# A change to a kernel

A Trainium2 kernel in Tile. Each change is traced through the code before it is run; then its result is given, and at the end why.

## The inputs

From the reference program:

~~~python
D_MODEL = 4096
BATCH = 1
SEQ = 256
DEPTH = 1
MIX_WIDTH = D_MODEL
NSA_WIDTH = D_MODEL // 2
GM_WIDTH = D_MODEL // 4
MEM_WIDTH = D_MODEL // 4
DH = 128
N_HEADS_NSA = NSA_WIDTH // DH
HEADS_PER_GROUP = 4
N_KV = N_HEADS_NSA // HEADS_PER_GROUP
KV_WIDTH = N_KV * DH
N_BRANCH = 3
CMP_LEN = 32
CMP_STRIDE = 16
SLC_BLOCK = 64
SLC_RATIO = SLC_BLOCK // CMP_STRIDE
TOP_N = 16
WINDOW = 512
Q_BLOCK = 128
CHUNK = 128
GM_GROUPS = 4
GM_DG = GM_WIDTH // GM_GROUPS
MEM_LEN = 256
MEM_HEADS = 4
MEM_DH = MEM_WIDTH // MEM_HEADS
LN_EPS = 1e-5
SPLIT_SIZES = (NSA_WIDTH,
               KV_WIDTH, KV_WIDTH,
               KV_WIDTH, KV_WIDTH,
               KV_WIDTH, KV_WIDTH,
               N_HEADS_NSA * N_BRANCH,
               NSA_WIDTH,
               GM_WIDTH, GM_WIDTH, GM_WIDTH,
               MEM_WIDTH, MEM_WIDTH)
IN_WIDTH = 2 * NSA_WIDTH + 6 * KV_WIDTH + N_HEADS_NSA * N_BRANCH + 3 * GM_WIDTH + 2 * MEM_WIDTH
_first_inputs = setup_inputs
~~~

The reference program's inputs, by name, type and shape:

~~~text
x: float32 [1, 256, 4096]
mem: float32 [1, 256, 4096]
w_in: float32 [4096, 12336]
w_cmp_k1: float32 [4096, 128]
w_cmp_k2: float32 [128, 128]
w_cmp_v1: float32 [4096, 128]
w_cmp_v2: float32 [128, 128]
pe_cmp_k: float32 [32, 128]
pe_cmp_v: float32 [32, 128]
gm_ln_g: float32 [1024]
gm_ln_b: float32 [1024]
w_spatial: float32 [4, 128, 128]
b_spatial: float32 [4, 128]
w_mem_kv: float32 [4096, 2048]
w_out: float32 [4096, 4096]
ln_g: float32 [4096]
ln_b: float32 [4096]
~~~

## The kernel

This version passes the check below. Parts that the changes do not touch are left out, as marked.

~~~python
import heapq
from contextlib import ExitStack
import concourse.bass as bass
import concourse.tile as tile
from concourse import mybir
from concourse.masks import make_identity
from concourse._compat import with_exitstack
F32 = mybir.dt.float32
F32R = mybir.dt.float32r
AF = mybir.ActivationFunctionType
OP = mybir.AluOpType
AX = mybir.AxisListType
P = 128
D_MODEL = 4096
SEQ = 256
NT = SEQ // P
KT = D_MODEL // P
DH = 128
HEADS = 16
HG = 4
KV = 4
N_CMP = 15
CMP_STRIDE = 16
CMP_LEN = 32
GM_GROUPS = 4
LN_EPS = 1e-5
ALPHA = 2.0 ** 0.25
SCALE = DH ** -0.5
MSCALE = 256 ** -0.5
FAR = 1e30
# ... lines 31 to 34 left out
def slope(h):
    return 2.0 ** (-8.0 * (h + 1) / HEADS)
def bcast_rows(ap, n):
    return bass.AP(tensor=ap.tensor, offset=ap.offset, ap=[[0, P], [1, n]])
@with_exitstack
def decoder_layer(ctx: ExitStack, tc: tile.TileContext, x, mem, w_in, w_cmp_k1, w_cmp_k2, w_cmp_v1,
                  w_cmp_v2, pe_cmp_k, pe_cmp_v, gm_ln_g, gm_ln_b, w_spatial, b_spatial, w_mem_kv,
                  w_out, ln_g, ln_b, out):
    nc = tc.nc
    x2, mem2, out2 = x[0], mem[0], out[0]
    const = ctx.enter_context(tc.tile_pool(name="const", bufs=1))
    pages = ctx.enter_context(tc.tile_pool(name="pages", bufs=18))
    wp = ctx.enter_context(tc.tile_pool(name="wp", bufs=3))
    work = ctx.enter_context(tc.tile_pool(name="work", bufs=2))
    psum = ctx.enter_context(tc.tile_pool(name="psum", bufs=4, space=bass.MemoryType.PSUM))
    ctx.enter_context(tc.manual_schedule())
    def page(dtype, name):
        return pages.tile([P, 2048], dtype, name=name, tag="pg")
    def side_bank(name):
        return psum.tile([P, 512], F32, name=name, tag="sd", bufs=4)
    queue, seq, now = [], [0], [0]
# ... lines 56 to 68 stand in the diff
        while queue and queue[0][0] <= now[0]:
            ready, s, cost, fn = heapq.heappop(queue)
            if cost and spent and spent + cost > BUDGET:
                kept.append((ready, s, cost, fn))
                continue
            spent += cost
            fn()
        for k in kept:
            heapq.heappush(queue, k)
    ident = const.tile([P, P], F32, name="ident")
    make_identity(nc, ident)
    eps = const.tile([P, 1], F32, name="eps")
    nc.gpsimd.memset(eps, LN_EPS)
    dist = const.tile([P, SEQ], F32, name="dist")
    nc.gpsimd.iota(dist, pattern=[[-1, SEQ]], base=P, channel_multiplier=1,
                   allow_small_or_imprecise_dtypes=True)
    nc.gpsimd.affine_select(dist, dist, pattern=[[-1, SEQ]], base=P, channel_multiplier=1,
                            compare_op=OP.is_ge, fill=FAR)
    distc = const.tile([P, NT, N_CMP], F32, name="distc")
    nc.gpsimd.iota(distc, pattern=[[P, NT], [-CMP_STRIDE, N_CMP]], base=1 - CMP_LEN,
                   channel_multiplier=1, allow_small_or_imprecise_dtypes=True)
    nc.gpsimd.affine_select(distc, distc, pattern=[[P, NT], [-CMP_STRIDE, N_CMP]], base=1 - CMP_LEN,
                            channel_multiplier=1, compare_op=OP.is_ge, fill=FAR)
    maskc = const.tile([P, NT, N_CMP], F32, name="maskc")
    nc.gpsimd.memset(maskc, 1.0)
    nc.gpsimd.affine_select(maskc, maskc, pattern=[[P, NT], [-CMP_STRIDE, N_CMP]], base=1 - CMP_LEN,
                            channel_multiplier=1, compare_op=OP.is_ge, fill=0.0)
    alibic = const.tile([P, NT, HEADS, N_CMP], F32, name="alibic")
# ... lines 97 to 102 stand in the diff
    wsT = const.tile([P, GM_GROUPS, P], F32, name="wsT")
    bT = const.tile([P, GM_GROUPS], F32, name="bT")
# ... lines 105 to 121 stand in the diff
            nc.tensor.transpose(ps[:, 32:32 + CMP_LEN], pe[:CMP_LEN, 1, :DH], ident[:CMP_LEN, :CMP_LEN])
            nc.tensor.transpose(ps[:, 64:64 + GM_GROUPS], pe[:GM_GROUPS, 0, DH:2 * DH],
                                ident[:GM_GROUPS, :GM_GROUPS])
            later(lambda: (nc.vector.tensor_copy(peT.rearrange("p a l -> p (a l)"), ps[:, 0:64]),
                           nc.vector.tensor_copy(bT, ps[:, 64:64 + GM_GROUPS])))
        def t2():
            ps = side_bank("ps_ws")
# ... lines 129 to 144 stand in the diff
            for b in range(2):
                for t in range(NT):
                    c = (2 * i + b) * P
                    nc.tensor.transpose(ps[:, b * SEQ + t * P:b * SEQ + (t + 1) * P],
                                        nat[:, t, c:c + P], ident)
            pb = ps.rearrange("p (b t) -> p b t", b=2)
            def evac():
                split_from(pb, pv[:, 2 * i:2 * i + 2, 0, :], pv[:, 2 * i:2 * i + 2, 1, :])
            if steps_between:
                later(evac)
            else:
                evac()
# ... lines 157 to 164 stand in the diff
            self.order, self.done, self.name = order, done, name
            self.acc = None
    chunks = []
    memp = [None] * 8
    xp = [None] * 8
    yp = {}
    def x_op(kt, part, t, src):
        return src[kt // 4][:, ((kt % 4) * 2 + part) * SEQ + t * P:((kt % 4) * 2 + part) * SEQ + (t + 1) * P]
    natural = list(range(KT))
    def add(w, col, width, src, done, name, order=natural):
        chunks.append(Chunk(w, col, width, src, order, done, name))
    def to_nat(c, fn=None, name="nat"):
        t = work.tile([P, NT, 512], F32, name=name, tag="nat")
        for i in range(NT):
            if fn:
                fn(t[:, i, :], c.acc[i], i)
# ... lines 181 to 183 left out
    def nat_to_T(nat, evac, name):
        def half(i):
            ps = side_bank(name)
            for b in range(2):
                for t in range(NT):
                    c = (2 * i + b) * P
                    nc.tensor.transpose(ps[:, b * SEQ + t * P:b * SEQ + (t + 1) * P], nat[:, t, c:c + P], ident)
            later(lambda: evac(i, ps))
# ... lines 192 to 194 left out
    def done_km(j):
        def f(c):
            nat = to_nat(c)
            if j == 0:
                kmT[0] = page(F32, "kmT")
            kv = kmT[0].rearrange("p (b t) -> p b t", b=8)
            nat_to_T(nat, lambda i, ps: nc.vector.tensor_copy(
                kv[:, 4 * j + 2 * i:4 * j + 2 * i + 2, :], ps.rearrange("p (b t) -> p b t", b=2)), "ps_km")
        return f
    def done_vm(j):
        def f(c):
            if j == 0:
                vm[0] = page(F32, "vm")
            v = vm[0].rearrange("p (t n) -> p t n", t=NT)
            for i in range(NT):
                nc.scalar.activation(v[:, i, j * 512:(j + 1) * 512], c.acc[i], AF.Copy)
        return f
    def silu_nat(c, name):
        t = work.tile([P, NT, 512], F32, name=name, tag="nat")
# ... lines 214 to 223 left out
        def f(c):
            if j == 0:
                zmT[0] = page(F32, "zmT").rearrange("p (j b t) -> p j b t", j=2, b=4)
            nat_to_T(silu_nat(c, "zm"), half_T(zmT[0][:, j], "zm"), "ps_zm")
        return f
    def y_page(first, name):
        pg = page(F32R, name)
        yp[first // 4] = pg
        return pg.rearrange("p (b s t) -> p b s t", b=4, s=2)
    def gated(ps, z, dst, lo_dst, name):
        y = work.tile([P, 512], F32, name=name, tag="y")
        nc.vector.tensor_tensor(y.rearrange("p (b t) -> p b t", b=z.shape[1]), ps, z, op=OP.mult)
        yv = y.rearrange("p (b t) -> p b t", b=z.shape[1])
        later(lambda: split_from(yv, dst, lo_dst))
    def done_qm(j):
        def f(c):
            if j == 0:
                qmT[0] = page(F32, "qmT").rearrange("p (j b t) -> p j b t", j=2, b=4)
            def scaled(o, a, i):
                nc.scalar.activation(o, a, AF.Copy, scale=MSCALE)
            nat_to_T(to_nat(c, scaled, "qm"), half_T(qmT[0][:, j], "qm"), "ps_qm")
            later(lambda: mem_attention(j), 4, 0.0)
        return f
    def mem_attention(j):
        kv = kmT[0].rearrange("p (b t) -> p b t", b=8)
        vv = vm[0].rearrange("p (t n) -> p t n", t=NT)
        yv = y_page(24 + 4 * j, f"y_mem{j}")
        prob, pT, ops = {}, {}, []
        def scores(t):
            ps = side_bank("ps_ms")
            for hh in range(2):
                for b in range(2):
                    blk = 2 * hh + b
                    nc.tensor.matmul(ps[:, hh * SEQ:(hh + 1) * SEQ], qmT[0][:, j, blk, t * P:(t + 1) * P],
                                     kv[:, 4 * j + blk, :], start=(b == 0), stop=(b == 1))
            def soft():
# ... lines 260 to 276 stand in the diff
            for m in range(2):
                for t in range(NT):
                    nc.tensor.transpose(ps[:, m * SEQ + t * P:m * SEQ + (t + 1) * P],
                                        prob[t][:, hh * SEQ + m * P:hh * SEQ + (m + 1) * P], ident)
            pt = work.tile([P, 512], F32, name="pTm", tag="pT", bufs=3)
            pT[hh] = pt
            later(lambda: nc.scalar.activation(pt, ps, AF.Copy))
        def pv(hh):
            ps = side_bank("ps_mo")
            for b in range(2):
                for m in range(2):
                    n = ((2 * j + hh) * 2 + b) * P
                    nc.tensor.matmul(ps[:, b * SEQ:(b + 1) * SEQ], vv[:, m, n:n + P],
                                     pT[hh][:, m * SEQ:(m + 1) * SEQ], start=(m == 0), stop=(m == 1))
# ... lines 291 to 296 stand in the diff
            nat = to_nat(c)
            pg = page(F32, f"blk{which}").rearrange("p (a g t) -> p a g t", a=2, g=KV)
            def evac(i, ps):
                for a in range(2):
                    pe = peT[:, which, a * CMP_STRIDE:(a + 1) * CMP_STRIDE]
                    nc.vector.tensor_tensor(
                        pg[:, a, 2 * i:2 * i + 2, :].rearrange("p g (j l) -> p (g j) l", l=CMP_STRIDE),
                        ps.rearrange("p (j l) -> p j l", l=CMP_STRIDE),
                        pe[:, None, :].to_broadcast([P, 32, CMP_STRIDE]), op=OP.add)
            nat_to_T(nat, evac, "ps_c")
            later(lambda: compress(which, pg), 4)
        return f
    def compress(which, pg):
        w1d = (w_cmp_k1, w_cmp_v1)[which]
# ... lines 311 to 328 stand in the diff
            nc.scalar.activation(t[:, 0, :], acc[0][:, :n], AF.Copy)
            nc.vector.tensor_tensor(t[:, 1, :], t[:, 0, :], t[:, 0, :], op=OP.mult)
            nc.vector.tensor_tensor(t[:, 2, :], t[:, 1, :], t[:, 0, :], op=OP.mult)
            nc.vector.scalar_tensor_tensor(t[:, 3, :], t[:, 2, :], GELU_A, t[:, 0, :], op0=OP.mult, op1=OP.add)
            nc.scalar.activation(t[:, 4, :], t[:, 3, :], AF.Tanh, scale=GELU_C)
        def gelu2():
            nc.vector.tensor_scalar(t[:, 1, :], t[:, 4, :], 1.0, 0.5, op0=OP.add, op1=OP.mult)
            nc.vector.tensor_tensor(t[:, 5, :], t[:, 1, :], t[:, 0, :], op=OP.mult)
        def second():
            ps = side_bank("ps_c2")
            if which == 0:
                nc.tensor.matmul(ps[:, :n], w2[:, 0, :], t[:, 5, :], start=True, stop=True)
                later(lambda: nc.vector.tensor_copy(kcT.rearrange("p g j -> p (g j)"), ps[:, :n]))
            else:
                for g in range(KV):
                    nc.tensor.matmul(ps[:N_CMP, g * DH:(g + 1) * DH], t[:, 5, g * N_CMP:(g + 1) * N_CMP],
# ... lines 345 to 350 left out
    kswT, vsw = [None], [None]
    def done_k(br):
        def f(c):
            if br == 0:
                kswT[0] = page(F32, "kswT").rearrange("p (g r t) -> p g r t", g=KV, r=2)
            nat = to_nat(c)
            def evac(i, ps):
                nc.scalar.activation(kswT[0][:, 2 * i:2 * i + 2, br, :], ps.rearrange("p (g t) -> p g t", g=2),
                                     AF.Copy)
            nat_to_T(nat, evac, "ps_k")
        return f
    def done_v(br, lo, hi, src=0):
        def f(c):
            if vsw[0] is None:
                vsw[0] = page(F32, "vsw").rearrange("p (r t n) -> p r t n", r=2, t=NT)
            for i in range(NT):
                nc.scalar.activation(vsw[0][:, br, i, lo:hi], c.acc[i][:, src:src + hi - lo], AF.Copy)
        return f
    def done_vg(c):
        done_v(1, 280, 512)(c)
        for i in range(NT):
            nc.scalar.activation(gates[:, i, :], c.acc[i][:, 232:280], AF.Sigmoid)
    zq = {}
    def done_zn(g):
        def f(c):
            zq[g] = page(F32, f"zq{g}").rearrange("p (a h t) -> p a h t", a=2, h=HG)
            nat_to_T(silu_nat(c, "zn"), half_T(zq[g][:, 0], "zn"), "ps_zn")
        return f
    def done_q(g):
        def f(c):
            def scaled(o, a, i):
                nc.scalar.activation(o, a, AF.Copy, scale=SCALE)
            nat_to_T(to_nat(c, scaled, "q"), half_T(zq[g][:, 1], "q"), "ps_q")
            later(lambda: nsa(g), 4)
        return f
# ... lines 386 to 484 stand in the diff
            if j == 0:
                vraw[0] = page(F32, "vraw").rearrange("p (t n) -> p t n", t=NT)
                gmst[0] = const.tile([P, NT, 2, 6], F32, name="gmst")
            for i in range(NT):
                nc.scalar.activation(vraw[0][:, i, j * 512:(j + 1) * 512], c.acc[i], AF.Copy)
                nc.vector.bn_stats(gmst[0][:, i, j, :], c.acc[i])
            if j == 1:
                gm_norm()
        return f
    def gm_norm():
        gb = [work.tile([P, 2, 512], F32, name=n, tag="nat") for n in ("gmg", "gmb")]
        gv = [t.rearrange("p a n -> p (a n)") for t in gb]
        nc.sync.dma_start(gv[0], bcast_rows(gm_ln_g, 1024))
        nc.sync.dma_start(gv[1], bcast_rows(gm_ln_b, 1024))
        mv = const.tile([P, NT, 4], F32, name="gmmv")
# ... lines 500 to 506 left out
        def norm(i):
# ... lines 508 to 526 left out
        items = [(0, stats), (0, lambda: None), (0, stats2), (0, lambda: norm(0)), (0, lambda: norm(1))]
# ... lines 528 to 531 left out
    def done_zg(j):
        def f(c):
            z = silu_nat(c, "zg")
            for i in range(NT):
                s = svb[0][:, i, j * 512:(j + 1) * 512]
                nc.vector.tensor_tensor(s, s, z[:, i, :], op=OP.mult)
        return f
    def done_u(j):
        def f(c):
            nat = work.tile([P, NT, 512], F32, name="yg", tag="nat")
            for i in range(NT):
                nc.vector.tensor_tensor(nat[:, i, :], c.acc[i], svb[0][:, i, j * 512:(j + 1) * 512], op=OP.mult)
            yv = y_page(16 + 4 * j, f"y_gm{j}")
            def evac(i, ps):
                split_from(ps.rearrange("p (b t) -> p b t", b=2), yv[:, 2 * i:2 * i + 2, 0, :],
# ... lines 547 to 593 stand in the diff
        add(w_mem_kv, 1024 + 512 * j, 512, memp, done_vm(j), f"vm{j}")
    for j in range(2):
        add(w_in, O_ZM + 512 * j, 512, xp, done_zm(j), f"zm{j}")
    for j in range(2):
        add(w_in, O_QM + 512 * j, 512, xp, done_qm(j), f"qm{j}")
    add(w_in, O_KC, 512, xp, done_cmp(0), "kc")
    add(w_in, O_VC, 512, xp, done_cmp(1), "vc")
    add(w_in, O_KS, 512, xp, done_k(0), "ks")
    add(w_in, O_VS, 512, xp, done_v(0, 0, 512), "vs")
    add(w_in, O_KW, 512, xp, done_k(1), "kw")
    add(w_in, O_VW, 280, xp, done_v(1, 0, 280), "vw")
    add(w_in, O_VW + 280, 280, xp, done_vg, "vg")
    for g in range(KV):
        add(w_in, O_ZN + 512 * g, 512, xp, done_zn(g), f"zn{g}")
        add(w_in, O_Q + 512 * g, 512, xp, done_q(g), f"q{g}")
    for j in range(2):
        add(w_in, O_V + 512 * j, 512, xp, done_gv(j), f"gv{j}")
    for j in range(2):
        add(w_in, O_ZG + 512 * j, 512, xp, done_zg(j), f"zg{j}")
    for j in range(2):
        add(w_in, O_U + 512 * j, 512, xp, done_u(j), f"u{j}")
    y_order = list(range(24, 32)) + list(range(0, 16)) + list(range(16, 24))
# ... lines 616 to 674 stand in the diff
        products(i, 1)
        if i < 16 and i % 2 == 0 and i // 2 + 1 < 8:
            g = i // 2 + 1
            memp[g] = page(F32R, f"mem{g}")
            transposed_group(mnat[g], memp[g], "ps_m", False)
        if i == 17:
            build_alibic()
            load_small()
        if c.name == "vm1" and k % 4 == 0:
            g = k // 4
            xp[g] = page(F32R, f"x{g}")
# ... lines 686 to 697 stand in the diff
def kernel(**inputs):
    import numpy as _np
    import concourse.bacc as _bacc
    import concourse.tile as _tile
    from concourse import mybir as _mybir
    from concourse.bass_utils import run_bass_kernel_spmd as _run
    nc = _bacc.Bacc("TRN2", target_bir_lowering=False, num_devices=1, dynamic_dma_scratch_size=1024)
    arrays, args = {}, []
    for name in _INS:
        a = _np.ascontiguousarray(inputs[name])
        arrays[f"in_{name}_dram"] = a
        args.append(nc.dram_tensor(f"in_{name}_dram", a.shape, _mybir.dt.from_np(a.dtype), kind="ExternalInput").ap())
    for i, (shape, dtype) in enumerate(_OUTS):
        dt = _mybir.dt.from_np(_np.dtype(dtype))
        args.append(nc.dram_tensor(f"out_{i}_dram", shape, dt, kind="ExternalOutput").ap())
# ... lines 713 to 716 left out
~~~

## The check

Each version is built for the chip and then run in the instruction-level simulator with its race detector on. The run must end, and the outputs must be finite and agree with the reference within bounds. A version can fail by a data race, a semaphore race, a deadlock, NaN or inf, wrong values, a read of memory that it has not written, or a refusal by the build. The simulator fills memory that was never written with NaN and refuses most reads of bytes that still belong to an earlier tile. Tile gives a tile its slot at its first write; tiles of one tag take their slots in the order in which the code first writes them, while other ready work may be reordered; a deadlock over slots is found when the kernel is built. The race detector takes semaphore waits and drains, with what follows from them, as order. Queue order serves between TensorE's matmuls and transposes, except in the row-tile case below; on another engine it does not order a compute instruction's write after an earlier compute instruction's read, whatever the distance. It also counts as data races, when nothing orders them, two engines on one PSUM bank and 32-partition quadrant, reads included; two matmuls from different row tiles of one tiling mode into one bank and quadrant; and two Pool instructions in which different Q7 cores both read or both write the same 16 partitions, the cores being counted from each operand's start partition. A wait on an engine's compute instruction covers its earlier compute instructions. Most reads of SBUF or PSUM bytes last written under another tensor's name are refused, padding included.

## Change 1, to the kernel above

~~~diff
--- before.py
+++ after.py
@@ -56,13 +56,13 @@
     def later(fn, delay=1, cost=0.0):
         seq[0] += 1
         heapq.heappush(queue, (now[0] + delay, seq[0], cost, fn))
-    def chain(items, delay=1):
-        items = list(items)
+    def chain(items):
+        items = [it if len(it) == 3 else (1,) + it for it in items]
         def go(i):
-            items[i][1]()
+            items[i][2]()
             if i + 1 < len(items):
-                later(lambda: go(i + 1), delay, items[i + 1][0])
-        later(lambda: go(0), delay, items[0][0])
+                later(lambda: go(i + 1), *items[i + 1][:2])
+        later(lambda: go(0), *items[0][:2])
     BUDGET = 1.1
     def run_side():
         spent, kept = 0.0, []
@@ -97,6 +97,11 @@
     def build_alibic():
         for h in range(HEADS):
             nc.vector.tensor_scalar_mul(alibic[:, :, h, :], distc, -slope(h))
+    fst = const.tile([P, NT, 8, 6], F32, name="fst")
+    lnc = const.tile([P, NT, 35], F32R, name="lnc")
+    mv = const.tile([P, NT, 5], F32, name="mv")
+    nc.gpsimd.memset(lnc.bitcast(F32), 0.0)
+    nc.gpsimd.memset(lnc[:, :, 2:35:32].bitcast(F32), 1.0)
     gates = const.tile([P, NT, HEADS * 3], F32, name="gates")
     kcT = const.tile([P, KV, N_CMP], F32, name="kcT")
     vcn = const.tile([N_CMP, KV, DH], F32, name="vcn")
@@ -105,17 +110,16 @@
     peT = const.tile([P, 2, CMP_LEN], F32, name="peT")
     w2 = const.tile([P, 2, DH], F32, name="w2")
     def load_small():
-        nc.sync.dma_start(w2[:, 0, :], w_cmp_k2)
-        nc.sync.dma_start(w2[:, 1, :], w_cmp_v2)
         pe = work.tile([P, 2, 512], F32, name="pe", tag="nat")
-        nc.sync.dma_start(pe[:CMP_LEN, 0, :DH], pe_cmp_k)
-        nc.sync.dma_start(pe[:CMP_LEN, 1, :DH], pe_cmp_v)
-        nc.sync.dma_start(pe[:GM_GROUPS, 0, DH:2 * DH], b_spatial)
         ws = work.tile([P, 2, 512], F32, name="ws", tag="nat")
         wsv = ws[:, 0, :].rearrange("p (g s) -> p g s", g=GM_GROUPS)
-        nc.sync.dma_start(wsv, w_spatial.rearrange("g t s -> t g s"))
-        nc.gpsimd.affine_select(wsv, wsv, pattern=[[0, GM_GROUPS], [-1, P]], base=0,
-                                channel_multiplier=1, compare_op=OP.is_ge, fill=0.0)
+        for k, (dst, src) in enumerate((
+                (w2[:, 0, :], w_cmp_k2), (w2[:, 1, :], w_cmp_v2), (pe[:CMP_LEN, 0, :DH], pe_cmp_k),
+                (pe[:CMP_LEN, 1, :DH], pe_cmp_v), (pe[:GM_GROUPS, 0, DH:2 * DH], b_spatial),
+                (wsv, w_spatial.rearrange("g t s -> t g s")))):
+            later(lambda dst=dst, src=src: nc.sync.dma_start(dst, src), k + 1)
+        later(lambda: nc.gpsimd.affine_select(wsv, wsv, pattern=[[0, GM_GROUPS], [-1, P]], base=0,
+                                              channel_multiplier=1, compare_op=OP.is_ge, fill=0.0), 8)
         def t1():
             ps = side_bank("ps_small")
             nc.tensor.transpose(ps[:, 0:CMP_LEN], pe[:CMP_LEN, 0, :DH], ident[:CMP_LEN, :CMP_LEN])
@@ -129,16 +133,19 @@
             for g in range(GM_GROUPS):
                 nc.tensor.transpose(ps[:, g * P:(g + 1) * P], wsv[:, g, :], ident)
             later(lambda: nc.scalar.activation(wsT.rearrange("p g t -> p (g t)"), ps, AF.Copy))
-        later(t1, 6, 0.3)
-        later(t2, 8, 0.5)
+        later(t1, 9, 0.3)
+        later(t2, 11, 0.5)
     def split_from(src, hi, lo):
         nc.scalar.activation(hi, src, AF.Copy)
         nc.vector.tensor_tensor(lo, src, hi.bitcast(F32), op=OP.subtract)
-    def load_rows(src, kg, name):
+    def load_rows(src, kg, name, pieces=1):
         t = work.tile([P, NT, 512], F32, name=name, tag="nat")
-        nc.sync.dma_start(t, src[:, kg * 512:(kg + 1) * 512].rearrange("(t p) d -> p t d", p=P))
+        v = src[:, kg * 512:(kg + 1) * 512].rearrange("(t p) d -> p t d", p=P)
+        for q in range(pieces):
+            c = slice(q * 512 // pieces, (q + 1) * 512 // pieces)
+            nc.sync.dma_start(t[:, :, c], v[:, :, c])
         return t
-    def transposed_group(nat, pg, name, steps_between):
+    def transposed_group(nat, pg, name, steps_between, after=lambda i: None):
         pv = pg.rearrange("p (b s t) -> p b s t", b=4, s=2)
         def half(i):
             ps = side_bank(name)
@@ -157,8 +164,9 @@
         if steps_between:
             chain([(0.45, lambda: half(0)), (0.45, lambda: half(1))])
         else:
-            half(0)
-            half(1)
+            for i in range(2):
+                half(i)
+                after(i)
     class Chunk:
         def __init__(self, w, col, width, ops, order, done, name):
             self.w, self.col, self.width, self.ops = w, col, width, ops
@@ -260,17 +268,19 @@
                 nm = work.tile([P, 8], F32, name="nm", tag="st", bufs=6)
                 nc.vector.tensor_reduce(nm[:, 0:2], ps.rearrange("p (h m) -> p h m", h=2), axis=AX.X,
                                         op=OP.max, negate=True)
-                pr = work.tile([P, 512], F32, name="pm", tag="sm", bufs=5)
-                for hh in range(2):
-                    nc.scalar.activation(pr[:, hh * SEQ:(hh + 1) * SEQ], ps[:, hh * SEQ:(hh + 1) * SEQ], AF.Exp,
-                                         bias=nm[:, hh:hh + 1], accum_out=nm[:, 2 + hh:3 + hh])
+                pr = work.tile([P, 512], F32, name="pm", tag="sm", bufs=6)
                 prob[t] = pr
+                def exps():
+                    for hh in range(2):
+                        nc.scalar.activation(pr[:, hh * SEQ:(hh + 1) * SEQ], ps[:, hh * SEQ:(hh + 1) * SEQ], AF.Exp,
+                                             bias=nm[:, hh:hh + 1], accum_out=nm[:, 2 + hh:3 + hh])
                 def norm():
                     nc.vector.reciprocal(nm[:, 4:6], nm[:, 2:4])
                     for hh in range(2):
                         nc.vector.tensor_scalar_mul(pr[:, hh * SEQ:(hh + 1) * SEQ],
                                                     pr[:, hh * SEQ:(hh + 1) * SEQ], nm[:, 4 + hh:5 + hh])
-                later(norm)
+                later(exps)
+                later(norm, 2)
             later(soft)
         def trans(hh):
             ps = side_bank("ps_mt")
@@ -291,6 +301,7 @@
             later(lambda: gated(ps.rearrange("p (b t) -> p b t", b=2), zmT[0][:, j, 2 * hh:2 * hh + 2, :],
                                 yv[:, 2 * hh:2 * hh + 2, 0, :], yv[:, 2 * hh:2 * hh + 2, 1, :], "ym"))
         chain([(1.7, lambda: scores(0)), (1.7, lambda: scores(1)), (0, lambda: None), (0, lambda: None),
+               (0, lambda: None),
                (0.45, lambda: trans(0)), (0.45, lambda: trans(1)), (1.7, lambda: pv(0)), (1.7, lambda: pv(1))])
     def done_cmp(which):
         def f(c):
@@ -311,18 +322,16 @@
         acc = [None]
         w1 = {}
         def load(i):
-            w1[i] = work.tile([P, 8, P], F32, name="w1", tag="w1", bufs=2)
-            nc.sync.dma_start(w1[i], w1d[i * 1024:(i + 1) * 1024, :].rearrange("(l p) h -> p l h", p=P))
+            w1[i] = page(F32, "w1").rearrange("p (l h) -> p l h", h=P)
+            nc.sync.dma_start(w1[i], w1d[i * 2048:(i + 1) * 2048, :].rearrange("(l p) h -> p l h", p=P))
         def mm(i):
             if i == 0:
                 acc[0] = side_bank("ps_h")
             for l in range(8 * i, 8 * i + 8):
                 a, r = divmod(l, CMP_STRIDE)
                 blk = pg[:, a].rearrange("p g (j l) -> p g j l", l=CMP_STRIDE)[:, :, a:a + N_CMP, r]
-                nc.tensor.matmul(acc[0][:, :KV * N_CMP].rearrange("p (g j) -> p g j", g=KV), w1[i][:, l % 8, :],
+                nc.tensor.matmul(acc[0][:, :KV * N_CMP].rearrange("p (g j) -> p g j", g=KV), w1[i // 2][:, l % 16, :],
                                  blk, start=(l == 0), stop=(l == CMP_LEN - 1))
-            if i + 2 < 4:
-                load(i + 2)
         n = KV * N_CMP
         t = work.tile([P, 6, n], F32, name="gelu", tag="gelu", bufs=1)
         def gelu():
@@ -386,99 +395,94 @@
     def nsa(g):
         yv = y_page(4 * g, f"y_nsa{g}")
         zT, qT = zq[g][:, 0], zq[g][:, 1]
-        items = []
-        for t in range(NT):
-            items += nsa_block(g, t, yv, zT, qT)
+        a, b = (nsa_block(g, t, yv, zT, qT) for t in range(NT))
+        items = [a["cmp"], b["cmp"]] + a["scores"] + b["scores"][:2] + a["norm"] + b["scores"][2:]
+        items += a["out"] + b["norm"] + b["out"]
         chain(items)
     def nsa_block(g, t, yv, zT, qT):
         nk = (t + 1) * P
         d = dist[:, SEQ - nk:]
-        st = {}
-        def begin():
-            st["s"] = work.tile([P, 64], F32, name="coef", tag="coef", bufs=2)
+        hu = 2 - t
+        s = work.tile([P, 64], F32, name="coef", tag="coef", bufs=4)
+        pc = work.tile([P, HG, 16], F32, name="pc", tag="pc", bufs=4)
+        pcv = pc[:, :, :N_CMP]
+        probs, pT, o = {}, {}, [None]
         def cmp_scores():
-            begin()
             ps = side_bank("ps_sc")
             for h in range(HG):
                 nc.tensor.matmul(ps[:, h * N_CMP:(h + 1) * N_CMP], qT[:, h, t * P:(t + 1) * P], kcT[:, g, :],
                                  start=True, stop=True)
-            later(lambda: cmp_soft(ps))
-        def cmp_soft(ps):
-            pc = work.tile([P, HG, 16], F32, name="pc", tag="pc", bufs=2)
-            s, p = st["s"], pc[:, :, :N_CMP]
-            st["pc"] = pc
-            nc.vector.tensor_tensor(p, ps[:, :HG * N_CMP].rearrange("p (h j) -> p h j", h=HG),
-                                    alibic[:, t, 4 * g:4 * g + 4, :], op=OP.add)
-            nc.vector.tensor_reduce(s[:, 48:52], p, axis=AX.X, op=OP.max, negate=True)
-            nc.vector.tensor_tensor(p, p, s[:, 48:52, None].to_broadcast([P, HG, N_CMP]), op=OP.add)
-            nc.scalar.activation(p, p, AF.Exp)
+            def soft():
+                nc.vector.tensor_tensor(pcv, ps[:, :HG * N_CMP].rearrange("p (h j) -> p h j", h=HG),
+                                        alibic[:, t, 4 * g:4 * g + 4, :], op=OP.add)
+                nc.vector.tensor_reduce(s[:, 48:52], pcv, axis=AX.X, op=OP.max, negate=True)
+                nc.vector.tensor_tensor(pcv, pcv, s[:, 48:52, None].to_broadcast([P, HG, N_CMP]), op=OP.add)
             def fin():
-                nc.vector.tensor_tensor(p, p, maskc[:, t, None, :].to_broadcast([P, HG, N_CMP]), op=OP.mult)
-                nc.vector.tensor_reduce(s[:, 0:12:3], p, axis=AX.X, op=OP.add)
-            later(fin)
-        def scores(h):
+                nc.vector.tensor_tensor(pcv, pcv, maskc[:, t, None, :].to_broadcast([P, HG, N_CMP]), op=OP.mult)
+                nc.vector.tensor_reduce(s[:, 0:12:3], pcv, axis=AX.X, op=OP.add)
+            later(soft, 1)
+            later(lambda: nc.scalar.activation(pcv, pcv, AF.Exp), 2)
+            later(fin, 3)
+        def scores(u):
             ps = side_bank("ps_s")
-            nc.tensor.matmul(ps[:, :2 * nk].rearrange("p (r k) -> p r k", r=2), qT[:, h, t * P:(t + 1) * P],
-                             kswT[0][:, g, :, :nk], start=True, stop=True)
-            later(lambda: soft(h, ps))
-        def soft(h, ps):
-            s = st["s"]
-            p = work.tile([P, 2, SEQ], F32, name="p", tag="sm", bufs=5)
-            st["p", h] = p
-            nc.vector.scalar_tensor_tensor(p[:, :, :nk], d[:, None, :].to_broadcast([P, 2, nk]),
-                                           -slope(4 * g + h),
-                                           ps[:, :2 * nk].rearrange("p (r k) -> p r k", r=2),
-                                           op0=OP.mult, op1=OP.add)
-            nc.vector.tensor_reduce(s[:, 24 + 2 * h:26 + 2 * h], p[:, :, :nk], axis=AX.X, op=OP.max, negate=True)
-            for r in range(2):
-                nc.scalar.activation(p[:, r, :nk], p[:, r, :nk], AF.Exp,
-                                     bias=s[:, 24 + 2 * h + r:25 + 2 * h + r],
-                                     accum_out=s[:, 3 * h + 1 + r:3 * h + 2 + r])
+            p = work.tile([P, hu, 2, nk], F32, name="p", tag="sm", bufs=6)
+            psv = ps.rearrange("p (h r k) -> p h r k", h=hu, r=2)
+            for i in range(hu):
+                h = hu * u + i
+                probs[h] = p[:, i]
+                nc.tensor.matmul(psv[:, i], qT[:, h, t * P:(t + 1) * P], kswT[0][:, g, :, :nk], start=True, stop=True)
+            def soft():
+                for i in range(hu):
+                    nc.vector.scalar_tensor_tensor(p[:, i], d[:, None, :].to_broadcast([P, 2, nk]),
+                                                   -slope(4 * g + hu * u + i), psv[:, i], op0=OP.mult, op1=OP.add)
+                nc.vector.tensor_reduce(s[:, 24 + 2 * hu * u:24 + 2 * hu * (u + 1)],
+                                        p.rearrange("p h r k -> p (h r) k"), axis=AX.X, op=OP.max, negate=True)
+            def exps():
+                for i in range(hu):
+                    h = hu * u + i
+                    for r in range(2):
+                        nc.scalar.activation(p[:, i, r], p[:, i, r], AF.Exp,
+                                             bias=s[:, 24 + 2 * h + r:25 + 2 * h + r],
+                                             accum_out=s[:, 3 * h + 1 + r:3 * h + 2 + r])
+            later(soft, 1)
+            later(exps, 2)
         def coefs():
-            s = st["s"]
             nc.vector.tensor_scalar_max(s[:, 0:12], s[:, 0:12], 1e-30)
             nc.vector.reciprocal(s[:, 12:24], s[:, 0:12])
             nc.vector.tensor_tensor(s[:, 12:24], s[:, 12:24], gates[:, t, 12 * g:12 * g + 12], op=OP.mult)
-            p = st["pc"][:, :, :N_CMP]
-            nc.vector.tensor_tensor(p, p, s[:, 12:24:3, None].to_broadcast([P, HG, N_CMP]), op=OP.mult)
+            nc.vector.tensor_tensor(pcv, pcv, s[:, 12:24:3, None].to_broadcast([P, HG, N_CMP]), op=OP.mult)
         def weigh(h):
-            s = st["s"]
             for r in range(2):
-                nc.vector.tensor_scalar_mul(st["p", h][:, r, :nk], st["p", h][:, r, :nk],
-                                            s[:, 13 + 3 * h + r:14 + 3 * h + r])
+                nc.vector.tensor_scalar_mul(probs[h][:, r], probs[h][:, r], s[:, 13 + 3 * h + r:14 + 3 * h + r])
         def trans(r, kb):
             ps = side_bank("ps_pt")
             n = P if r < 2 else N_CMP
             for h in range(HG):
-                src = st["p", h][:, r, kb * P:(kb + 1) * P] if r < 2 else st["pc"][:, h, :N_CMP]
+                src = probs[h][:, r, kb * P:(kb + 1) * P] if r < 2 else pcv[:, h]
                 nc.tensor.transpose(ps[:n, h * P:(h + 1) * P], src, ident)
             pt = work.tile([P, 512], F32, name="pT", tag="pT", bufs=3)
-            st["pT", r, kb] = pt
+            pT[r, kb] = pt
             later(lambda: nc.scalar.activation(pt[:n], ps[:n], AF.Copy))
-        terms = [(r, kb) for kb in range(t + 1) for r in range(2)]
-        terms = [(2, 0)] + terms
+        terms = [(2, 0)] + [(r, kb) for kb in range(t + 1) for r in range(2)]
         def pv(i):
             r, kb = terms[i]
             if i == 0:
-                st["o"] = side_bank("ps_o")
+                o[0] = side_bank("ps_o")
             w = vcn[:, g, :] if r == 2 else vsw[0][:, r, kb, g * DH:(g + 1) * DH]
             n = P if r < 2 else N_CMP
-            nc.tensor.matmul(st["o"], w, st["pT", r, kb][:n], start=(i == 0), stop=(i == len(terms) - 1))
+            nc.tensor.matmul(o[0], w, pT[r, kb][:n], start=(i == 0), stop=(i == len(terms) - 1))
             if i == len(terms) - 1:
-                later(lambda: gated(st["o"].rearrange("p (b t) -> p b t", b=HG), zT[:, :, t * P:(t + 1) * P],
+                later(lambda: gated(o[0].rearrange("p (b t) -> p b t", b=HG), zT[:, :, t * P:(t + 1) * P],
                                     yv[:, :, 0, t * P:(t + 1) * P], yv[:, :, 1, t * P:(t + 1) * P], "yn"))
-        items = [(0.2, cmp_scores)]
-        items += [(0.43 * (t + 1), lambda h=h: scores(h)) for h in range(HG)]
-        items += [(0, lambda: None), (0, lambda: None), (0, coefs)]
-        items += [(0, lambda h=h: (weigh(h), weigh(h + 1))) for h in (0, 2)]
-        tr = [(0.45, lambda a=a: trans(*a)) for a in terms]
-        pvs = [(0.86, lambda i=i: pv(i)) for i in range(len(terms))]
-        both = [tr[0], tr[1]]
+        out = [(1, 0.45, lambda: trans(*terms[0])), (0, 0.45, lambda: trans(*terms[1]))]
         for i in range(len(terms)):
-            both.append(pvs[i])
+            out.append((1, 0.86, lambda i=i: pv(i)))
             if i + 2 < len(terms):
-                both.append(tr[i + 2])
-        return items + both
+                out.append((0, 0.2, lambda i=i: trans(*terms[i + 2])))
+        return {"cmp": (0, 0.2, cmp_scores),
+                "scores": [(1, 0.86, lambda u=u: scores(u)) for u in range(HG // hu)],
+                "norm": [(2, 0, coefs), (1, 0, lambda: (weigh(0), weigh(1))), (1, 0, lambda: (weigh(2), weigh(3)))],
+                "out": out}
     vraw, svb, gmst = [None], [None], [None]
     def done_gv(j):
         def f(c):
@@ -547,47 +551,68 @@
                            yv[:, 2 * i:2 * i + 2, 1, :])
             nat_to_T(nat, evac, "ps_yg")
         return f
-    res, fst, gbp = [None] * 4, [None], [None] * 4
+    res, gb = [None] * 4, [None] * 2
+    xr, gr = {}, {}
     def res_of(i, n):
         return res[2 * i + n // 4][:, (n % 4) * 512:(n % 4 + 1) * 512]
     def before_out(n):
-        return load_rows(x2, n, "xr")
-    xr = {}
+        xr[n] = load_rows(x2, n, "xr")
+        gr[n] = work.tile([P, NT, 512], F32, name="gr", tag="nat")[:, 0, :]
+        nc.sync.dma_start(gr[n], bcast_rows(ln_g[n * 512:(n + 1) * 512], 512))
+    def load_gb(s):
+        t = page(F32, "gbraw")
+        gb[s] = page(F32R, "gb")
+        nc.gpsimd.memset(t[0:35], 0.0)
+        for p0 in (0, 32):
+            for r, n, v in ((0, 2, ln_g), (2, 1, ln_b)):
+                v = v[s * 2048:(s + 1) * 2048]
+                nc.sync.dma_start(t[p0 + r:p0 + r + n], bass.AP(tensor=v.tensor, offset=v.offset,
+                                                                ap=[[0, n], [1, 2048]]))
+        def parts(q):
+            c = slice(q * 512, (q + 1) * 512)
+            nc.scalar.activation(gb[s][0:35, c], t[0:35, c], AF.Copy)
+            nc.vector.tensor_tensor(gb[s][32:35, c], t[32:35, c], gb[s][32:35, c].bitcast(F32), op=OP.subtract)
+        for q in range(4):
+            later(lambda q=q: parts(q), 4 + 2 * q)
+    def residual(n, i, acc):
+        if n % 4 == 0:
+            res[2 * i + n // 4] = page(F32, f"res{i}_{n}")
+        r = res_of(i, n)
+        nc.vector.scalar_tensor_tensor(r, xr[n][:, i, :], ALPHA, acc, op0=OP.mult, op1=OP.add)
+        nc.vector.bn_stats(fst[:, i, n, :], r)
+    def times_g(n, i):
+        r = res_of(i, n)
+        nc.vector.tensor_tensor(r, r, gr[n], op=OP.mult)
     def done_out(n):
         def f(c):
-            if n == 0:
-                fst[0] = const.tile([P, NT, 8, 6], F32, name="fst")
-            for i in range(NT):
-                if n % 4 == 0:
-                    res[2 * i + n // 4] = page(F32, f"res{i}_{n}")
-                r = res_of(i, n)
-                nc.vector.scalar_tensor_tensor(r, xr[n][:, i, :], ALPHA, c.acc[i], op0=OP.mult, op1=OP.add)
-                nc.vector.bn_stats(fst[0][:, i, n, :], r)
-            if n == 7:
-                last_norm()
-        return f
-    def load_gb():
-        for k, src in enumerate((ln_g, ln_b)):
-            for s in range(2):
-                gbp[2 * k + s] = page(F32, f"gb{k}{s}")
-                nc.sync.dma_start(gbp[2 * k + s], bcast_rows(src[s * 2048:(s + 1) * 2048], 2048))
-    def last_norm():
-        mv = const.tile([P, NT, 5], F32, name="mv")
-        for i in range(NT):
-            nc.vector.bn_aggr(mv[:, i, 0:2], fst[0][:, i].rearrange("p a s -> p (a s)"))
-            nc.scalar.activation(mv[:, i, 2:3], mv[:, i, 1:2], AF.Sqrt, bias=eps)
-        for i in range(NT):
-            nc.vector.reciprocal(mv[:, i, 3:4], mv[:, i, 2:3])
-            nc.vector.scalar_tensor_tensor(mv[:, i, 4:5], mv[:, i, 0:1], -1.0, mv[:, i, 3:4], op0=OP.mult, op1=OP.mult)
-        for i in range(NT):
-            for n in range(4):
-                r = res[2 * i + n // 2][:, (n % 2) * 1024:(n % 2 + 1) * 1024]
-                g = gbp[n // 2][:, (n % 2) * 1024:(n % 2 + 1) * 1024]
-                b = gbp[2 + n // 2][:, (n % 2) * 1024:(n % 2 + 1) * 1024]
-                nc.scalar.activation(r, r, AF.Identity, bias=mv[:, i, 4:5], scale=mv[:, i, 3:4])
-                nc.vector.tensor_tensor(r, r, g, op=OP.mult)
-                nc.vector.tensor_tensor(r, r, b, op=OP.add)
-                nc.sync.dma_start(out2[i * P:(i + 1) * P, n * 1024:(n + 1) * 1024], r)
+            for i in range(NT):
+                residual(n, i, c.acc[i])
+            for i in range(NT):
+                times_g(n, i)
+        return f
+    lnr = [None] * NT
+    def ln_coefs(i):
+        nc.vector.bn_aggr(mv[:, i, 0:2], fst[:, i].rearrange("p a s -> p (a s)"))
+        nc.scalar.activation(mv[:, i, 2:3], mv[:, i, 1:2], AF.Sqrt, bias=eps)
+        nc.vector.reciprocal(mv[:, i, 3:4], mv[:, i, 2:3])
+        nc.vector.scalar_tensor_tensor(mv[:, i, 4:5], mv[:, i, 0:1], -1.0, mv[:, i, 3:4], op0=OP.mult, op1=OP.mult)
+        nmr = mv[:, i, 4:5].to_broadcast([P, 2])
+        nc.vector.tensor_copy(lnc[:, i, 0:33:32], nmr)
+        nc.vector.tensor_tensor(lnc[:, i, 1:34:32], nmr, lnc[:, i, 0:33:32].bitcast(F32), op=OP.subtract)
+    def ln_rows(i):
+        ps = side_bank("ps_lnc")
+        nc.tensor.transpose(ps[:35, :P], lnc[:, i, :].bitcast(F32), ident)
+        lnr[i] = work.tile([35, P], F32R, name="lnr", tag="lnr", bufs=2)
+        nc.vector.tensor_copy(lnr[i], ps[:35, :P])
+    def ln_piece(i, n):
+        ps = side_bank("ps_ln")
+        c = slice((n % 4) * 512, (n % 4 + 1) * 512)
+        nc.tensor.matmul(ps, lnr[i], gb[n // 4][0:35, c], start=True, stop=True)
+        def out():
+            r = res_of(i, n)
+            nc.vector.scalar_tensor_tensor(r, r, mv[:, i, 3:4], ps, op0=OP.mult, op1=OP.add)
+            nc.sync.dma_start(out2[i * P:(i + 1) * P, n * 512:(n + 1) * 512], r)
+        return out
     for j in range(2):
         add(w_mem_kv, 512 * j, 512, memp, done_km(j), f"km{j}")
     for j in range(2):
@@ -616,59 +641,67 @@
     for n in range(8):
         add(w_out, 512 * n, 512, yp, done_out(n), f"out{n}", y_order)
     KG = 2
+    LEAD = 5
+    NS = KT // KG
     steps = [(c, k) for c in chunks for k in range(0, KT, KG)]
     nsteps = len(steps)
+    tail = nsteps - NS
     raw, parts = {}, {}
-    def load(i):
+    def load(i, pieces=1):
         if i >= nsteps:
             return
         c, k = steps[i]
-        t = wp.tile([P, KG, 512], F32, name="w", tag="w", bufs=3)
+        t = wp.tile([P, KG, 512], F32, name="w", tag="w", bufs=4)
         r0 = c.order[k] * P
-        nc.sync.dma_start(t[:, :, :c.width],
-                          c.w[r0:r0 + KG * P, c.col:c.col + c.width].rearrange("(k p) n -> p k n", p=P))
+        src = c.w[r0:r0 + KG * P, c.col:c.col + c.width].rearrange("(k p) n -> p k n", p=P)
+        for q in range(pieces):
+            ks = slice(q * KG // pieces, (q + 1) * KG // pieces)
+            nc.sync.dma_start(t[:, ks, :c.width], src[:, ks])
         raw[i] = t
     def split(i, j):
         if i >= nsteps:
             return
         c = steps[i][0]
-        hi = wp.tile([P, 512], F32R, name="wh", tag="wh", bufs=4)
-        lo = wp.tile([P, 512], F32R, name="wl", tag="wl", bufs=4)
+        if i >= tail and i % 3:
+            if j == 0:
+                parts[i] = page(F32R, "wt").rearrange("p (j s n) -> p j s n", j=KG, s=2)
+            hi, lo = parts[i][:, j, 0], parts[i][:, j, 1]
+        else:
+            hi = wp.tile([P, 512], F32R, name="wh", tag="wh", bufs=4)
+            lo = wp.tile([P, 512], F32R, name="wl", tag="wl", bufs=4)
         split_from(raw[i][:, j, :c.width], hi[:, :c.width], lo[:, :c.width])
         parts[i, j] = hi, lo
-    def products(i, j):
+    def products(i, j, tiles=range(NT)):
         c, k = steps[i]
-        hi, lo = parts.pop((i, j))
+        hi, lo = parts[i, j]
         kt = c.order[k + j]
         first, last = k + j == 0, k + j == KT - 1
-        for t in range(NT):
+        for t in tiles:
             a = c.acc[t][:, :c.width]
             xh, xl = x_op(kt, 0, t, c.ops), x_op(kt, 1, t, c.ops)
             nc.tensor.matmul(a, xh, lo[:, :c.width], start=first, stop=False)
             nc.tensor.matmul(a, xl, hi[:, :c.width], start=False, stop=False)
             nc.tensor.matmul(a, xh, hi[:, :c.width], start=False, stop=last)
     mnat = {}
-    mnat[0] = load_rows(mem2, 0, "mn")
-    load(0)
+    mnat[0] = load_rows(mem2, 0, "mn", 2)
+    load(0, 2)
     mnat[1] = load_rows(mem2, 1, "mn")
     load(1)
+    load(2)
     memp[0] = page(F32R, "mem0")
-    transposed_group(mnat[0], memp[0], "ps_m", False)
-    split(0, 0)
-    split(0, 1)
-    for i in range(nsteps):
+    transposed_group(mnat[0], memp[0], "ps_m", False, lambda i: split(0, i))
+    for i in range(tail):
         now[0] = i
         c, k = steps[i]
         if k == 0:
             c.acc = [psum.tile([P, 512], F32, name=f"acc{t}", tag="acc", bufs=4) for t in range(NT)]
-        load(i + 2)
+        load(i + 3)
         if i < 16 and i % 2 == 0 and i // 2 + 2 < 8:
             mnat[i // 2 + 2] = load_rows(mem2, i // 2 + 2, "mn")
         if c.name.startswith("out") and k == 4:
-            n = int(c.name[3:])
-            xr[n] = before_out(n)
-            if n == 1:
-                load_gb()
+            before_out(int(c.name[3:]))
+        if c.name in ("out2", "out3") and k == 8:
+            load_gb(int(c.name[3:]) - 2)
         split(i + 1, 0)
         products(i, 0)
         split(i + 1, 1)
@@ -686,12 +719,47 @@
             nat = load_rows(x2, g, "xn")
             later(lambda nat=nat, g=g: transposed_group(nat, xp[g], "ps_x", True), 1)
         if k == KT - KG:
-            if c.name == "out7":
-                c.done(c)
-            else:
-                later(lambda c=c: c.done(c), 1)
+            later(lambda c=c: c.done(c), 1)
+        run_side()
+    c = chunks[-1]
+    c.acc = [psum.tile([P, 512], F32, name=f"acc{t}", tag="acc", bufs=4) for t in range(NT)]
+    side = []
+    for k in range(NS + LEAD):
+        i = tail + k
+        now[0] = i
+        load(i + 3)
+        if k == 2:
+            before_out(7)
+            nc.scalar.activation(mv[:, 0, 2:3], eps, AF.Sqrt)
+        split(i + 1, 0)
+        if k < NS:
+            products(i, 0, (0,))
+        if k >= LEAD:
+            products(i - LEAD, 0, (1,))
+        split(i + 1, 1)
+        if k < NS:
+            products(i, 1, (0,))
+        if k >= LEAD:
+            products(i - LEAD, 1, (1,))
+        if k == NS - 1:
+            residual(7, 0, c.acc[0])
+            ln_coefs(0)
+        if k == NS:
+            times_g(7, 0)
+            ln_rows(0)
+        if k > NS:
+            side += [ln_piece(0, n) for n in range(2 * (k - NS - 1), min(8, 2 * (k - NS)))]
+            for f in side:
+                f()
+            side = []
         run_side()
     assert not queue, len(queue)
+    residual(7, 1, c.acc[1])
+    ln_coefs(1)
+    times_g(7, 1)
+    ln_rows(1)
+    for n in range(8):
+        ln_piece(1, n)()
 _INS = ["x", "mem", "w_in", "w_cmp_k1", "w_cmp_k2", "w_cmp_v1", "w_cmp_v2", "pe_cmp_k", "pe_cmp_v",
         "gm_ln_g", "gm_ln_b", "w_spatial", "b_spatial", "w_mem_kv", "w_out", "ln_g", "ln_b"]
 _OUTS = [((1, SEQ, D_MODEL), "float32")]
~~~

### Trace

1. Hunks in order.
- `chain`: items become (delay, cost, fn).
- New const tile `lnc` (F32R, [P,2,35]), with `fst` and `mv` moved up beside it; two Pool memsets on `lnc`.
- `load_small`: DMAs deferred by 1..6 steps, select at 8, `t1` at 9, `t2` at 11; tag "nat".
- `load_rows` in pieces; `transposed_group` gains `after`.
- `mem_attention`: exps deferred, "sm" bufs 5→6, one more idle item.
- `compress`: `w1` moves to pages (16×128); `load(i + 2)` removed from `mm`.
- `nsa`: two blocks interleaved; "coef" and "pc" bufs 4; "sd" and "sm" order changes.
- Output: `gr` ("nat"), `load_gb` (two pages each), `lnc`/`lnr`, a K=35 F32R matmul.
- Weights: "w" bufs 3→4, `load(i + 3)`, tail parts in pages.
- Tail loop: tile 1 lags tile 0 by LEAD=5 steps.

2. Tail indices. Chunks: 4+2+2+7+8+6+8 = 37, NS=16, nsteps=592, tail=576. The condition `i >= tail and i % 3` sends multiples of 3 to "wh"/"wl", each `bufs=4`. 576 = 3·192, so those steps are 576, 579, 582, 585, 588, 591. Each takes two "wh" slots (j=0,1).

3. Are the "wh" slots freed in time? `parts.pop` became a plain read, and `products(i - LEAD, j, (1,))` reads parts of step i at k = i−576+5.
- Parts of 576 are written at main-loop step 575 (`split(i + 1, …)`). Last readers are at k=5.
- Parts of 579 are written at k=2, taking slots freed by step 575, whose readers ran in the main loop. Live: (576,0), (576,1), (579,0), (579,1), four of four.
- Parts of 582 are written at k=5. `split(582, 0)` is the fifth live tile and needs the slot of (576,0), last read by `products(576, 0, (1,))`, also at k=5.

4. Order inside k=5: `split(582,0)`, `products(581,0,(0,))`, `products(576,0,(1,))`, `split(582,1)`, `products(581,1,(0,))`, `products(576,1,(1,))`. The split is traced before the matmul that frees its slot. Is that a cycle? The ACT copy into hi of (582,0) waits for `products(576,0,(1,))` on PE. That matmul follows `products(581,0,(0,))`, which needs (581,0), split at k=4 into a page. Nothing there depends on ACT's blocked instruction, so PE proceeds and the slot frees. `split(582,1)` waits for `products(576,1,(1,))`, behind `products(581,1,(0,))`, whose parts also come from k=4. The same holds at k=8, 11 and 14. The old main loop had a looser form, with four slots for steps i and i+1. No cycle by instruction dependencies.

5. Tail pages (18 slots). Live during out7: `yp` 8 pages, `res` 4, `gb` 2, total 14; `xp` and `gbraw` are released earlier. At k, page parts from step 576+k−5 to 576+k+1 span seven steps. At k=6 that is 577..583: pages 577, 578, 580, 581, 583, five pages, total 19. So `split(583,0)` needs page 577, whose last reader is `products(577,1,(1,))` late in k=6. Before it on PE stand `products(582,0,(0,))`, `products(577,0,(1,))`, `products(582,1,(0,))`, needing only parts of 582 from k=5. These complete without (583,·). Is `res` counted properly? At n=4 `residual` opens `res[1]`, `res[3]`; all four stay to the end. At k=7 (578..584): 578, 580, 581, 583, 584, again one over, resolved the same way. Also y pages free up as the lagging tile passes them (y_mem first). The peak is tight but closes, as long as no side work blocks PE. `done_out(6)` runs at k=0 on DVE only.

6. "nat" tag, bufs=2, output phase. `before_out(n)` writes `xr[n]` and `gr[n]` at k=4 of chunk n, that is its third step. The previous pair is last read in `done_out(n-1)`, at the first step of chunk n. Both slots are free. In the tail, `before_out(7)` runs at k=2 after `done_out(6)` at k=0. For out0, the "yg" tile of `done_u(1)` is written at step 0 and transposed shortly after; a DMA waiting on sync stalls weight loads, which are three steps ahead. The `nat_to_T` schedule lines are left out.

7. `load_small` at i=17. `pe` is first written at step 20, `ws` at 23, both held until `t1` (26) and `t2` (28). `to_nat` of km0 runs at 16, km1 at 32; "xn" begins in vm1 (step 48). No overlap on the two slots. `t1` reads only DMA-written regions.

8. `compress`. `w1[i // 2][:, l % 16]` needs `load(0)` and `load(1)`, each 2048 rows, together 32·128 = 4096. The removed `load(i + 2)` implies the left-out lines call both; that call is not printed.

9. `nsa` slots. "sm": a has hu=2, two tiles of [P,2,2,128]; b has hu=1, four tiles; six of six. `psv` = 512 columns in both cases. Timeline with start T: a cmp and b cmp at T, a scores T+1, T+2, b scores T+3, T+4, a `coefs` T+6 (exps last at T+4), weigh T+7, T+8, b scores T+9, T+10. Then a out with 3 terms, before `BUDGET` holds anything back: trans T+11 twice, pv0 T+12, trans2, pv1 T+13, pv2 T+14. Each pv comes at least a step after its trans; the `pt` copy was queued inside trans with an earlier seq, so it is traced first. Again before `BUDGET` holds anything back, b `coefs` T+16, b out T+19 to about T+24. One group takes 32 steps (zn+q), so groups stay apart. "sd": `ps_o` plus at most three others; `ps_pt` frees after one step. "pT" bufs 3: at most three live.

10. `mem_attention`: scores(1) at T+1, soft T+2, exps T+3, norm T+4, trans(0) T+5. `nm[:, 2:4]` is written before `norm`.

11. Layer-norm algebra. `lnc` columns: 0 hi, 1 lo, 2 one, 32 hi, 33 lo, 34 one. `0:33:32` = {0,32}, `1:34:32` = {1,33}, `2:35:32` = {2,34}. `gb` rows 0,1 g_hi, 2 b_hi, 32,33 g_lo, 34 b_lo, rows 3..31 zero from `memset(t[0:35])`. The product is nmr·g + b; `r` was multiplied by `gr` after `bn_stats`; out = r·g·rstd + nmr·g + b. Correct. `fst` is filled for n=0..7 before `bn_aggr`. The dummy Sqrt into `mv[:, 0, 2:3]` is overwritten later.

12. Operands. The Pool memsets on `lnc` span 128 partitions from partition 0; `memset(t[0:35])` starts at 0, so core mapping is plain. The subtract's two SBUF inputs both start at partition 32. `lnc` is an F32R tile written through `bitcast(F32)` but read only as F32 by a transpose; `lnr` and `gb` are written as F32R. The final `scalar_tensor_tensor` has one PSUM input. The K=35 matmul gets its own "sd" bank at row position 0.

13. Tail pieces: k=17..20 give n=0..7 for tile 0. `assert not queue` holds as `done_out(6)` queues nothing. Space grows 4 KiB ("w") + 2 KiB ("sm") + about 2 KiB, less 8 KiB of "w1".

14. No certain fault was found. The riskiest places are the slot waits of steps 4 and 5, where a write is traced before the reader that frees its slot; they close because `products(i, …)` needs only parts split a step earlier. If the build under `manual_schedule` does not accept such waits, a deadlock is the likeliest failure. The forecast is a pass.

Verdict before the run: it passes the check (chance of passing: 62 in 100).

### Result

The version passed the check.

## Why change 1 passed

A near version failed with a data race:

~~~text
PsumBankConflict: PSUM bank conflict (core 0): PE WRITE(ps_ln_14918) and the earlier PE WRITE(ps_ln_14918) both use PSUM bank 2, partitions 0-31, and nothing orders them: the earlier instruction is PE instruction #7732 and engine PE is only synchronized with PE instructions through #7725. PSUM collision: two Tensor Engine matmuls from different row tiles (stationary operands at SBUF partitions 0 and 32, tiling mode 32x128) write the same PSUM bank quadrant (partitions 0-127 and 0-127) without ordering. The PE array runs different row tiles of one tiling mode concurrently; on trn2 this is NRT error 1004 (PSUM_COLLISION) at 4 or more fp32 columns per matmul and silently wrong sums at 1-2 colum [cut]
~~~

From that version to this one:

~~~diff
--- before.py
+++ after.py
@@ -101,5 +101,6 @@
     lnc = const.tile([P, NT, 35], F32R, name="lnc")
     mv = const.tile([P, NT, 5], F32, name="mv")
-    nc.gpsimd.memset(lnc.bitcast(F32), 1.0)
+    nc.gpsimd.memset(lnc.bitcast(F32), 0.0)
+    nc.gpsimd.memset(lnc[:, :, 2:35:32].bitcast(F32), 1.0)
     gates = const.tile([P, NT, HEADS * 3], F32, name="gates")
     kcT = const.tile([P, KV, N_CMP], F32, name="kcT")
@@ -562,4 +563,5 @@
         t = page(F32, "gbraw")
         gb[s] = page(F32R, "gb")
+        nc.gpsimd.memset(t[0:35], 0.0)
         for p0 in (0, 32):
             for r, n, v in ((0, 2, ln_g), (2, 1, ln_b)):
@@ -569,6 +571,5 @@
         def parts(q):
             c = slice(q * 512, (q + 1) * 512)
-            nc.scalar.activation(gb[s][0:3, c], t[0:3, c], AF.Copy)
-            nc.scalar.activation(gb[s][32:35, c], t[32:35, c], AF.Copy)
+            nc.scalar.activation(gb[s][0:35, c], t[0:35, c], AF.Copy)
             nc.vector.tensor_tensor(gb[s][32:35, c], t[32:35, c], gb[s][32:35, c].bitcast(F32), op=OP.subtract)
         for q in range(4):
@@ -607,6 +608,5 @@
         ps = side_bank("ps_ln")
         c = slice((n % 4) * 512, (n % 4 + 1) * 512)
-        nc.tensor.matmul(ps, lnr[i][0:3], gb[n // 4][0:3, c], start=True, stop=False)
-        nc.tensor.matmul(ps, lnr[i][32:35], gb[n // 4][32:35, c], start=False, stop=True)
+        nc.tensor.matmul(ps, lnr[i], gb[n // 4][0:35, c], start=True, stop=True)
         def out():
             r = res_of(i, n)
~~~

The riskiest new access is the layer-norm product in `ln_piece`. The hi parts of `gb` sit at partitions 0..2 and the lo parts at 32..34; `lnr` holds the same three rows at both places. The version holds because one instruction contracts all 35 rows: `nc.tensor.matmul(ps, lnr[i], gb[n // 4][0:35, c], start=True, stop=True)`. Each `ps_ln` bank therefore has a single TensorE writer.

The near version split the product into `lnr[i][0:3]` and `lnr[i][32:35]`, both accumulating into the same `ps`. The message matches this pair: `ps_ln`, bank 2, stationary operands at partitions 0 and 32, with #7732 not covered by the synchronisation through #7725.

The rule comes from the message, and the Trainium skill, "PSUM — Partial Sum Buffer", agrees. Matmuls from different row tiles of one tiling mode must not write one bank and quadrant without ordering. The chip raises error 1004 from 4 fp32 columns up, and these matmuls write 512.

The merged matmul also reads rows 3..31. `nc.gpsimd.memset(t[0:35], 0.0)` and the copy into `gb[s][0:35, c]` write them as zero, so they add nothing. Without those two lines the matmul would read unwritten rows (not run). The pass is a simulator result; the chip was not run.

The trace in hindsight. Step 12 decided it: the K=35 matmul has "its own "sd" bank at row position 0", with step 11's zero rows. The row-tile rule went unnamed, and step 14 ranked slot waits higher.

Step 5, "again one over" at k=7, is false: `yp[6]` is last read at k=6, so 7+4+2+5 = 18 pages.

Step 12, "read only as F32 by a transpose", is false: the subtract in `ln_coefs` also reads `lnc[:, i, 0:33:32].bitcast(F32)`. Nor is `lnc` written only through `bitcast(F32)`: the two writes in `ln_coefs` go to it as F32R.

Steps 6 and 8 rested on left-out lines. The result settles that the build accepts the slot waits of steps 4 and 5, and that both `w1` loads happen.

To carry over. When a change adds small-K matmuls that write one PSUM tile, compare the start partitions of their stationary operands, since different row tiles of one tiling mode into one bank and quadrant collide without a wait or an explicit drain. If one matmul spans the gap instead, check that the rows between are written as zero.
